# Opening of both Strassen streams widened from two column pairs to three, with new product order, mixer-constant setup and a split FFN tail

A Trainium2 kernel in Tile, reviewed for correctness before it was run.

## The reference

~~~python
import jax, jax.numpy as jnp
from jax import lax
import numpy as np
D_MODEL = 1024
BATCH = 1
SEQ = 1024
DEPTH = 1
CHUNK = 64
GLA_HEADS = 4
GLA_DK = D_MODEL // 2 // GLA_HEADS
GLA_DV = D_MODEL // GLA_HEADS
GLA_QK = GLA_HEADS * GLA_DK
GLA_V = GLA_HEADS * GLA_DV
GLA_GATE_RANK = 16
GLA_TAU = 16.0
SGU_GROUPS = 4
SGU_BLOCK = 128
SGU_WIDTH = D_MODEL
SGU_DG = SGU_WIDTH // SGU_GROUPS
D_FF = -(-8 * D_MODEL // (3 * 256)) * 256
EPS = 1e-6
IN_SPLITS = (GLA_QK, GLA_QK, GLA_V, GLA_V, GLA_GATE_RANK,
             SGU_WIDTH, SGU_WIDTH, D_MODEL, D_MODEL)
D_IN = int(sum(IN_SPLITS))
IN_OFFSETS = tuple(int(o) for o in np.cumsum(IN_SPLITS)[:-1])
kernel_name = "hybrid_gla_sgu_swiglu_sandwich"
def rmsnorm(x, g):
    xf = x.astype(jnp.float32)
    y = xf * lax.rsqrt(jnp.mean(xf * xf, axis=-1, keepdims=True) + EPS)
    return (y * g.astype(jnp.float32)).astype(x.dtype)
def gla_branch(q, k, v, r, a_low, w_gate_up, b_gate, gla_norm):
    B, S, _ = q.shape
    N = S // CHUNK
    f32 = jnp.float32
    def heads(t, d):
        return t.reshape(B, N, CHUNK, GLA_HEADS, d)
    qh = heads(q, GLA_DK).astype(f32) * (GLA_DK ** -0.5)
    kh = heads(k, GLA_DK).astype(f32)
    vh = heads(v, GLA_DV).astype(f32)
    logit = jnp.einsum('bsr,rk->bsk', a_low, w_gate_up) + b_gate
    log_a = heads(jax.nn.log_sigmoid(logit.astype(f32)) / GLA_TAU, GLA_DK)
    cum = jnp.cumsum(log_a, axis=2)
    tot = cum[:, :, -1]
    k_dec = kh * jnp.exp(tot[:, :, None] - cum)
    upd = jnp.einsum('bnchk,bnchv->bnhkv', k_dec, vh)
    decay = jnp.exp(tot)
    def step(state, inp):
        a_c, u_c = inp
        state = a_c[..., None] * state + u_c
        return state, state
    s0 = jnp.zeros((B, GLA_HEADS, GLA_DK, GLA_DV), f32)
    _, states = lax.scan(step, s0, (jnp.moveaxis(decay, 1, 0), jnp.moveaxis(upd, 1, 0)))
    states = jnp.moveaxis(states, 0, 1)
    o = jnp.einsum('bnchk,bnhkv->bnchv', qh, states)
    o = o * lax.rsqrt(jnp.mean(o * o, axis=-1, keepdims=True) + EPS) * gla_norm.astype(f32)
    o = o.reshape(B, S, GLA_V).astype(q.dtype)
    return o * jax.nn.silu(r)
def sgu_branch(u, v, ln_g, ln_b, w_spatial, b_spatial):
    B, S, _ = u.shape
    u = jax.nn.gelu(u)
    vf = jax.nn.gelu(v).reshape(B, S, SGU_GROUPS, SGU_DG).astype(jnp.float32)
    mu = jnp.mean(vf, axis=-1, keepdims=True)
    var = jnp.mean(jnp.square(vf - mu), axis=-1, keepdims=True)
    vn = (vf - mu) * lax.rsqrt(var + EPS) * ln_g.astype(jnp.float32) + ln_b.astype(jnp.float32)
    vn = vn.astype(u.dtype).reshape(B, S // SGU_BLOCK, SGU_BLOCK, SGU_GROUPS, SGU_DG)
    pos = np.arange(SGU_BLOCK)
    mask = (pos[None, :] // CHUNK) <= (pos[:, None] // CHUNK)
    w = jnp.where(mask[None], w_spatial, 0.0)
    mixed = jnp.einsum('gij,bnjgc->bnigc', w, vn) + b_spatial.T[:, :, None]
    return u * mixed.reshape(B, S, SGU_WIDTH)
def setup_inputs(seed: int = 0) -> dict:
    key = jax.random.key(seed)
    ks = jax.random.split(key, 20)
    L = DEPTH
    nrm = jax.random.normal
    def gain(k, shape):
        return 1.0 + 0.05 * nrm(k, shape, jnp.float32)
    return {
        "x": nrm(ks[0], (BATCH, SEQ, D_MODEL), jnp.float32),
        "norm_pre_mix": gain(ks[1], (L, D_MODEL)),
        "w_in": nrm(ks[2], (L, D_MODEL, D_IN), jnp.float32) * D_MODEL ** -0.5,
        "w_gate_up": nrm(ks[3], (L, GLA_GATE_RANK, GLA_QK), jnp.float32) * GLA_GATE_RANK ** -0.5,
        "b_gate": 0.01 * nrm(ks[4], (L, GLA_QK), jnp.float32),
        "gla_norm": gain(ks[5], (L, GLA_HEADS, GLA_DV)),
        "sgu_ln_g": gain(ks[6], (L, SGU_GROUPS, SGU_DG)),
        "sgu_ln_b": 0.02 * nrm(ks[7], (L, SGU_GROUPS, SGU_DG), jnp.float32),
        "w_spatial": nrm(ks[8], (L, SGU_GROUPS, SGU_BLOCK, SGU_BLOCK), jnp.float32) * SGU_BLOCK ** -0.5,
        "b_spatial": 1.0 + 0.02 * nrm(ks[9], (L, SGU_GROUPS, SGU_BLOCK), jnp.float32),
        "w_branch_gla": nrm(ks[10], (L, GLA_V, D_MODEL), jnp.float32) * GLA_V ** -0.5,
        "w_branch_sgu": nrm(ks[11], (L, SGU_WIDTH, D_MODEL), jnp.float32) * SGU_WIDTH ** -0.5,
        "w_out": nrm(ks[12], (L, D_MODEL, D_MODEL), jnp.float32) * D_MODEL ** -0.5,
        "norm_post_mix": gain(ks[13], (L, D_MODEL)),
        "norm_pre_ffn": gain(ks[14], (L, D_MODEL)),
        "w_ffn_in": nrm(ks[15], (L, D_MODEL, 2 * D_FF), jnp.float32) * D_MODEL ** -0.5,
        "w_ffn_out": nrm(ks[16], (L, D_FF, D_MODEL), jnp.float32) * D_FF ** -0.5,
        "norm_post_ffn": gain(ks[17], (L, D_MODEL)),
    }
def reference(x, norm_pre_mix, w_in, w_gate_up, b_gate, gla_norm, sgu_ln_g, sgu_ln_b,
              w_spatial, b_spatial, w_branch_gla, w_branch_sgu, w_out, norm_post_mix,
              norm_pre_ffn, w_ffn_in, w_ffn_out, norm_post_ffn):
    for l in range(DEPTH):
        a = rmsnorm(x, norm_pre_mix[l])
        proj = jnp.einsum('bsd,de->bse', a, w_in[l])
        q, k, v, r, a_low, su, sv, g_gla, g_sgu = jnp.split(proj, IN_OFFSETS, axis=-1)
        y_gla = gla_branch(q, k, v, r, a_low, w_gate_up[l], b_gate[l], gla_norm[l])
        y_sgu = sgu_branch(su, sv, sgu_ln_g[l], sgu_ln_b[l], w_spatial[l], b_spatial[l])
        merged = (jax.nn.sigmoid(g_gla) * jnp.einsum('bsv,vd->bsd', y_gla, w_branch_gla[l])
                  + jax.nn.sigmoid(g_sgu) * jnp.einsum('bsv,vd->bsd', y_sgu, w_branch_sgu[l]))
        mix = jnp.einsum('bsd,de->bse', merged, w_out[l])
        x = x + rmsnorm(mix, norm_post_mix[l])
        h = rmsnorm(x, norm_pre_ffn[l])
        gate, up = jnp.split(jnp.einsum('bsd,df->bsf', h, w_ffn_in[l]), 2, axis=-1)
        y = jnp.einsum('bsf,fd->bsd', jax.nn.silu(gate) * up, w_ffn_out[l])
        x = x + rmsnorm(y, norm_post_ffn[l])
    return x
_drawn_inputs = setup_inputs
def setup_inputs(seed=0):
    import zlib
    import numpy as np
    out = dict(_drawn_inputs(seed))
    spreads = {}
    factors = {}
    for name, (base, spread) in spreads.items():
        noise = np.random.default_rng([zlib.crc32(name.encode()), seed]).standard_normal(out[name].shape)
        drawn = base * np.exp(spread * noise) if base else spread * noise
        out[name] = __import__('jax').numpy.asarray(drawn.astype(out[name].dtype))
    for name, factor in factors.items():
        out[name] = (out[name] * factor).astype(out[name].dtype)
    return out
~~~

## The kernel before

This version passed the check below.

Parts that the change does not touch are left out, as marked.

~~~python
from contextlib import ExitStack
import concourse.bass as bass
import concourse.tile as tile
from concourse import mybir
from concourse.masks import make_identity
from concourse._compat import with_exitstack
F32 = mybir.dt.float32
F32R = mybir.dt.float32r
AF = mybir.ActivationFunctionType
ALU = mybir.AluOpType
PSUM = bass.MemoryType.PSUM
DRAM = bass.MemoryType.DRAM
P = 128
D = 1024
S = 1024
KT = D // P
NT = S // P
HEADS = 4
DK = 128
DV = 256
DFF = 2816
NF = DFF // P
EPS = 1e-6
OQ, OK, OV, OR, OA, OU, OSV, OG1, OG2 = 0, 512, 1024, 2048, 3072, 3088, 4112, 5136, 6160
@with_exitstack
def hybrid_block(ctx, tc, I, out):
# ... lines 27 to 29 left out
    cst = ctx.enter_context(tc.tile_pool(name="cst", bufs=1))
    pa = ctx.enter_context(tc.tile_pool(name="pa", bufs=14))
    pw = ctx.enter_context(tc.tile_pool(name="pw", bufs=4))
    pr = ctx.enter_context(tc.tile_pool(name="pr", bufs=4))
    pl = ctx.enter_context(tc.tile_pool(name="pl", bufs=2))
    px = ctx.enter_context(tc.tile_pool(name="px", bufs=11))
    py = ctx.enter_context(tc.tile_pool(name="py", bufs=2))
    pst = ctx.enter_context(tc.tile_pool(name="pst", bufs=4))
    pm = ctx.enter_context(tc.tile_pool(name="pm", bufs=8))
    ps = ctx.enter_context(tc.tile_pool(name="ps", bufs=4, space=PSUM))
    pt = ctx.enter_context(tc.tile_pool(name="pt", bufs=4, space=PSUM))
    pd = ctx.enter_context(tc.tile_pool(name="pd", bufs=1, space=DRAM))
    def dram(name, shape):
        return pd.tile(shape, F32, tag=name, name=name)
# ... lines 44 to 54 left out
    def big(dt, name):
        return pa.tile([P, 4, 512], dt, tag="A", name=name)
    def slot(name, shape=(P, 1024), dt=F32):
        return px.tile(list(shape), dt, tag="X", name=name)
    def load(name, src, shape=(P, 1024)):
        t = pl.tile(list(shape), F32, tag="L", name=name)
        nc.sync.dma_start(out=t, in_=src)
        return t
    def bank(name):
        return ps.tile([P, 512], F32, tag="mm", name=name)
    def tbank(name):
        return pt.tile([P, 512], F32, tag="tp", name=name)
    def small(name, shape):
        return pm.tile(shape, F32, tag="m", name=name)
    def split(hi, lo, src):
        a = nc.scalar.activation(hi, src, AF.Copy)
        return a, nc.vector.tensor_tensor(out=lo, in0=src, in1=hi, op=ALU.subtract)
    def by4(t):
        return t.rearrange("p (a b) -> p a b", a=4)
    def gain(name):
        return load(f"gain_{name}", I[name][0][None, :].broadcast_to([P, 1024]))
    mhalf = cst.tile([P, 8], F32, name="mhalf")
    nc.gpsimd.memset(mhalf, -0.5)
    ident = cst.tile([P, P], F32, name="ident")
    make_identity(nc, ident)
    def power(rs):
        nc.gpsimd.tensor_tensor(out=rs, in0=rs, in1=mhalf[:, : rs.shape[-1]], op=ALU.pow)
    def rsqrt_mean(ss, n, name):
        rs = small(f"rs_{name}", [P, ss.shape[-1]])
        nc.vector.tensor_scalar(out=rs, in0=ss, scalar1=1.0 / n, scalar2=EPS, op0=ALU.mult, op1=ALU.add)
        power(rs)
        return rs
    def prod3(acc, lh, ll, rh, rl, first, last, onto=False):
        nc.tensor.matmul(acc, lhsT=lh, rhs=rh, start=first, stop=False, skip_group_check=onto)
        nc.tensor.matmul(acc, lhsT=lh, rhs=rl, start=False, stop=False, skip_group_check=onto)
        nc.tensor.matmul(acc, lhsT=ll, rhs=rh, start=False, stop=last, skip_group_check=onto)
    class Background:
        def __init__(self):
            self.tasks = []
        def add(self, gen):
# ... lines 95 to 111 left out
    class Operands:
        def __init__(self, name):
            self.name = name
            self.raw = {}
            self.hl = {}
        def quad(self, r, c):
            if (r, c) not in self.raw:
                self.raw[r, c] = big(F32, f"{self.name}raw{r}{c}")
# ... lines 120 to 125 left out
        def tile(self, row, tt, gains=None):
            r = 1 - tt // 4
            cols = slice((tt % 4) * P, (tt % 4) * P + P)
            for c in range(2):
# ... lines 130 to 135 left out
                for j in range(4):
                    nc.scalar.activation(self.quad(r, c)[:, j, cols], b[:, j * P : (j + 1) * P], AF.Copy,
                                         scale=gains[:, c * 4 + j : c * 4 + j + 1])
        def first(self, tt):
            cols = slice((tt % 4) * P, (tt % 4) * P + P)
            self.put(1, self.raw[0, 0][:, :, cols], cols)
# ... lines 142 to 150 left out
        def rest(self):
# ... lines 152 to 154 left out
            for m in (7, 6, 3):
# ... lines 156 to 162 left out
                for i in range(2):
# ... lines 164 to 167 left out
                        src = s1[:, two[i]]
                        nc.vector.tensor_tensor(out=src, in0=src, in1=a11[:, two[i]], op=ALU.subtract)
                    else:
                        src = s4[i]
                    ins = split(hi[:, two[i]], lo[:, two[i]], src)
                    self.last = ins[1]
                    if m == 7:
                        self.hi7 = ins[0]
            self.raw = {}
    ORDER = (1, 7, 6, 2, 5, 4, 3)
    behind = {}
    class Pair:
        def __init__(self, name, W, c0, c1, done, funcs=(None, None)):
            self.name, self.W, self.c0, self.c1, self.done, self.funcs = name, W, c0, c1, done, funcs
            self.w = {}
            self.raw = None
            self.chain = None
            self.acc = {}
            self.u = self.p5 = None
            self.out = [None, None]
        def fetch(self):
            self.raw = []
            for k in range(2):
                t = pr.tile([P, 4, 256], F32, tag="raw", name=f"raw_{self.name}{k}")
                rows = self.W[k * 512 : (k + 1) * 512, :].rearrange("(k p) c -> p k c", p=P)
                if self.c1 == self.c0 + P:
                    nc.sync.dma_start(out=t, in_=rows[:, :, self.c0 : self.c0 + 256])
                else:
                    nc.sync.dma_start(out=t[:, :, 0:P], in_=rows[:, :, self.c0 : self.c0 + P])
                    nc.sync.dma_start(out=t[:, :, P:256], in_=rows[:, :, self.c1 : self.c1 + P])
                self.raw.append(t)
        def prepare(self, m):
            a, b = self.raw
            w11, w12, w21, w22 = a[:, :, 0:P], a[:, :, P:256], b[:, :, 0:P], b[:, :, P:256]
            tt = nc.vector.tensor_tensor
            if m in (5, 7):
                src = py.tile([P, 4, P], F32, tag="Y", name=f"wsum_{self.name}{m}")
# ... lines 205 to 213 left out
            else:
                src = {1: w11, 2: w21, 3: w22}[m]
            w = pw.tile([P, 2, 4, P], F32R, tag="w", name=f"w_{self.name}{m}")
            split(w[:, 0], w[:, 1], src)
            self.w[m] = w
        def product(self, m, A):
            hi, lo = A.hl[m]
            w = self.w.pop(m)
            base = {2: 1, 4: 7, 3: None if self.p5 else 5}.get(m)
            acc = self.acc[m] = self.acc[base] if base else bank(f"{self.name}_m{m}")
            for k in range(4):
                prod3(acc, w[:, 0, k], w[:, 1, k], hi[:, k], lo[:, k], base is None and k == 0, k == 3, base is not None)
            self.collect(m, acc)
        def collect(self, m, acc):
            tt = nc.vector.tensor_tensor
            def emit(col, half, in0, in1=None):
                if self.out[col] is None:
                    self.out[col] = slot(f"{self.name}_o{col}")
                o = self.out[col][:, half * 512 : half * 512 + 512]
                func = self.funcs[col]
                if in1 is None:
                    self.finish(col, half, o, in0, func or (AF.Copy, 1.0))
                else:
                    tt(out=o, in0=in0, in1=in1, op=ALU.add)
                    if func:
                        self.finish(col, half, o, o, func)
                self.done(self, col, half, o)
            if m == 1:
                self.u = slot(f"{self.name}_u", (P, 2, 512))
                nc.scalar.activation(self.u[:, 0], acc, AF.Copy)
            elif m == 2:
                emit(0, 1, acc)
            elif m == 6:
                u2, u3 = self.u[:, 0], self.u[:, 1]
                tt(out=u2, in0=acc, in1=u2, op=ALU.add)
                tt(out=u3, in0=self.acc[7], in1=u2, op=ALU.add)
                if self.p5:
                    emit(1, 0, u3, self.p5[0])
                    tt(out=self.p5[0], in0=self.p5[0], in1=u2, op=ALU.add)
            elif m == 5:
                if 6 in self.acc:
                    emit(1, 0, acc, self.u[:, 1])
                else:
                    self.p5 = [slot(f"{self.name}_p5", (P, 512))]
                    nc.scalar.activation(self.p5[0], acc, AF.Copy)
            elif m == 4:
                emit(0, 0, acc, self.u[:, 0])
            elif m == 3:
                emit(1, 1, acc, self.p5[0] if self.p5 else self.u[:, 0])
                self.acc = self.u = self.p5 = None
        def finish(self, col, half, o, src, func):
            nc.scalar.activation(o, src, func[0], scale=func[1])
    LEAD = 2
    class Stream:
        def __init__(self, pairs, A, twin):
            self.A = A
            self.todo = []
            self.hold = 11 if twin else 0
            if twin:
                a, b = pairs[:2]
                self.todo += [(p, m) for m in (1, 2, 5, 7, 6, 4, 3) for p in (a, b)]
                pairs = pairs[2:]
            for p in pairs:
                self.todo += [(p, m) for m in ORDER]
            self.extra = lambda at: None
            self.order = []
            for p, _ in self.todo:
                if p not in self.order:
                    self.order.append(p)
            self.at = 0
            self.ready = 0
            self.fetched = 0
        def fetch(self, n):
            while self.fetched < min(n, len(self.order)):
                self.order[self.fetched].fetch()
                self.fetched += 1
        def prepare(self, n):
            while self.ready < min(n, len(self.todo)):
                p, m = self.todo[self.ready]
                self.fetch(self.order.index(p) + 1)
                with tc.issue_after(behind[self.ready].ins) if self.ready in behind else ExitStack():
                    p.prepare(m)
                self.ready += 1
        def run(self, n=None, fill=0):
            end = len(self.todo) if n is None else min(len(self.todo), self.at + n)
            while self.at < end:
# ... lines 300 to 307 left out
    ones = cst.tile([P, 1], F32, name="ones")
    nc.vector.memset(ones, 1.0)
    zero = cst.tile([P, 1], F32, name="zero")
# ... lines 311 to 319 left out
    laterr = cst.tile([P, P], F32R, name="laterr")
    nc.vector.tensor_copy(laterr, later)
    decay = cst.tile([P, HEADS, 2, NT], F32, name="decay")
    vecs = cst.tile([P, 32], F32, name="vecs")
    ln_g, ln_b, gn, g_pfT = (vecs[:, 8 * i : 8 * i + 8] for i in range(4))
    A = Operands("a")
    def norm_tile(tt):
# ... lines 327 to 332 left out
        A.tile(a, tt)
    def store(dst, t):
        nc.gpsimd.dma_start(out=dst, in_=t)
    def to_dram(dst, base):
        def done(p, col, half, o):
            if (col, half) in ((0, 0), (1, 1)):
                store(dst[base + col], p.out[col])
# ... lines 340 to 342 left out
    def kq_done(h):
        def done(p, col, half, o):
            if (col, half) == (1, 1):
                heads[h]["k"], heads[h]["q"] = p.out
                heads[h]["kt"] = bg.add(k_rows(h))
        return done
    def v_done(h):
        def done(p, col, half, o):
            if (col, half) == (1, 1):
                heads[h]["vT"] = p.out
                heads[h]["scan"] = bg.add(scan(h))
        return done
    def r_done(h):
        def done(p, col, half, o):
            if (col, half) in ((0, 0), (1, 1)):
                bg.need(heads[h]["scan"])
                t = load(f"ot_{h}{col}", o_d[h * 2 + col])
                y = p.out[col]
                heads[h][col] = t.rearrange("p (i t) -> p i t", i=2)
                nc.vector.tensor_tensor(out=y, in0=t, in1=y, op=ALU.mult)
            if (col, half) == (1, 1):
                y = [t.rearrange("p (i t) -> p i t", i=2) for t in p.out]
                left_sums(sums_d["yg"], h, [[y[0][:, 0], y[1][:, 0]], [y[0][:, 1], y[1][:, 1]]], heads[h][0],
                          heads[h][1][:, 0])
                for c in range(2):
                    store(sums_d["yg"][2 * c : 2 * c + 2, h].rearrange("i p t -> p i t"), y[c])
        return done
    def sv_done(g):
        def done(p, col, half, o):
            if (col, half) == (1, 1):
                groups[g]["vT"] = p.out
                bg.add(spatial(g))
        return done
    low = {}
    def low_rank_weights():
        wa = pl.tile([P, KT, 32], F32, tag="L", name="wa")
        nc.gpsimd.memset(wa, 0.0)
        nc.gpsimd.dma_start(out=wa[:, :, 0:16], in_=w_in[:, OA : OA + 16].rearrange("(k p) c -> p k c", p=P))
        low["w"] = wa
    def low_rank_sums():
        low["al"] = tbank("al")
        for k in range(KT):
            for j in range(4):
                a = A.raw[1 - j // 2, k // 4][:, k % 4, j % 2 * 256 : j % 2 * 256 + 256]
                nc.tensor.matmul(low["al"][j * 32 : j * 32 + 32, 0:256], lhsT=low["w"][:, k], rhs=a, start=k == 0,
                                 stop=k == KT - 1)
    def low_rank():
        with tc.issue_after(A.last.ins):
            aw = slot("aw", (P, 768))
            al, wg = aw[:, 0:256], aw[:, 256:768]
            bias = small("bias_row", [P, 1])
            nc.vector.tensor_reduce(out=bias, in_=ident[:, 16:P:32], op=ALU.add, axis=mybir.AxisListType.X)
            nc.vector.tensor_scalar(out=al, in0=low["al"][:, 0:256], scalar1=bias, scalar2=None, op0=ALU.add)
        nc.gpsimd.memset(wg, 0.0)
        for j in range(4):
            nc.gpsimd.dma_start(out=wg[j * 32 : j * 32 + 16, :], in_=I["w_gate_up"][0])
            nc.gpsimd.dma_start(out=wg[j * 32 + 16 : j * 32 + 17, :], in_=I["b_gate"][0:1, :])
        vr = slot("vr", (32, P))
# ... lines 401 to 412 left out
    def decays(al, wg):
# ... lines 414 to 417 left out
        def logits(h):
            lgs = [tbank(f"lg_{h}{j}") for j in range(4)]
            first = None
            for i in range(2):
                for j in range(4):
# ... lines 423 to 426 left out
                    if not first:
                        first = mm
                        tc.add_manual_dep(first.ins, free.ins.name,
# ... lines 430 to 485 left out
    def scan(h):
# ... lines 487 to 489 left out
        def rows(half):
            v[half] = slot(f"v_{h}{half}", (P, 4, DV))
            for q in range(2):
# ... lines 493 to 499 left out
                yield
        def update(tt):
            ubs = [tbank(f"u_{h}{tt}{c}") for c in range(2)]
            for j in range(2):
# ... lines 504 to 513 left out
        for p in range(NT // 2):
            tt = 2 * p
            S = [pst.tile([P, DV], F32, tag="st", name=f"st_{h}{p}{i}") for i in range(4)]
# ... lines 517 to 561 left out
    LEFT = {1: 0, 7: 1, 2: 2, 4: 3, 6: 4, 3: 5, 5: 6}
    RIGHT = {6: 0, 5: 1, 4: 2, 7: 3}
# ... lines 564 to 572 left out
    def right_sums(name, dst, W, r0, r1, k):
        op = nc.vector.tensor_tensor
        for h in range(2):
            cols = slice(h * 256, h * 256 + 256)
            e = slot(f"{name}e{k}{h}", (P, 4, 256))
            for i, r in enumerate((r0, r1)):
                src = W[r : r + P, :].rearrange("p (c t) -> p c t", c=2)
                nc.sync.dma_start(out=e[:, 2 * i : 2 * i + 2], in_=src[:, :, cols])
            yield
            op(out=e[:, 3], in0=e[:, 3], in1=e[:, 1], op=ALU.subtract)
            op(out=e[:, 1], in0=e[:, 1], in1=e[:, 0], op=ALU.subtract)
            op(out=e[:, 0], in0=e[:, 3], in1=e[:, 0], op=ALU.add)
            op(out=e[:, 2], in0=e[:, 2], in1=e[:, 0], op=ALU.subtract)
            store(dst[:, k, :, cols].rearrange("i p t -> p i t"), e)
            yield
    def branch_sums(name, W):
        for k in range(4):
            side.add(right_sums(name, sums_d[name], W, 2 * k * P, (2 * k + 1) * P, k))
    def mixer_constants():
        wsp = slot("wsp", (P, 4, P))
        nc.sync.dma_start(out=wsp, in_=I["w_spatial"][0].rearrange("g i j -> i g j"))
        for _ in range(4):
            yield
        wT = cst.tile([P, 4, P], F32, name="wT")
        groups[0]["wT"] = wT
        b = tbank("wspT")
        for g in range(4):
            nc.tensor.transpose(b[:, g * P : (g + 1) * P], wsp[:, g], ident)
        nc.vector.tensor_copy(wT, by4(b))
        nc.vector.memset(wT[64:128, :, 0:64], 0.0)
        yield
        allone = slot("allone", (P, P))
        nc.vector.memset(allone, 1.0)
        rb = tbank("rowsum")
        nc.tensor.matmul(rb, lhsT=allone, rhs=wT.rearrange("p a b -> p (a b)"), start=True, stop=True)
        bsp = slot("bsp", (P, 4, P))
        nc.sync.dma_start(out=bsp, in_=I["b_spatial"][0:1].broadcast_to([P, 4, P]))
        bias = slot("bias", (P, 8, P))
        groups[0]["bias"] = bias
        for ct in range(8):
            g = ct // 2
            nc.vector.scalar_tensor_tensor(out=bias[:, ct], in0=rb[:, g * P : (g + 1) * P],
                                           scalar=ln_b[:, ct : ct + 1], in1=bsp[:, g], op0=ALU.mult, op1=ALU.add)
        yield
    def spatial(g):
        vT = groups[g]["vT"]
        wT, bias = groups[0]["wT"], groups[0]["bias"]
        vns = []
        for half in range(2):
            vn = slot(f"vn_{g}{half}", (P, 4, DV))
            for q in range(2):
                b = tbank(f"st_{g}{half}{q}")
                for j in range(2):
                    tt = half * 4 + q * 2 + j
                    for c in range(2):
                        nc.tensor.transpose(b[:, (j * 2 + c) * P : (j * 2 + c + 1) * P],
                                            vT[c][:, tt * P : (tt + 1) * P], ident)
                mv = small(f"mv_{g}{half}{q}", [P, 2, 2])
                for j in range(2):
                    bs = vn[:, q * 2 + j, 0:6]
                    nc.vector.bn_stats(out=bs, in_=b[:, j * DV : (j + 1) * DV])
                    nc.vector.bn_aggr(out=mv[:, j], in_=bs)
                rs = small(f"rsv_{g}{half}{q}", [P, 2])
                nc.vector.tensor_scalar(out=rs, in0=mv[:, :, 1], scalar1=EPS, scalar2=None, op0=ALU.add)
                power(rs)
# ... lines 638 to 646 left out
        for half in range(2):
# ... lines 648 to 653 left out
            for c in range(2):
# ... lines 655 to 659 left out
                nc.vector.scalar_tensor_tensor(out=by4(y[:, c]), in0=by4(mb), scalar=ln_g[:, ct : ct + 1],
                                               in1=bias[:, ct : ct + 1, :].broadcast_to([P, 4, P]), op0=ALU.mult,
                                               op1=ALU.add)
                yield
            nc.vector.tensor_tensor(out=y, in0=y, in1=ut, op=ALU.mult)
        left_sums(sums_d["ys"], g, [[y[:, 0], y[:, 1]] for y in ys], uts[1], uts[0][:, 0])
        for half in range(2):
            store(sums_d["ys"][half : 4 : 2, g].rearrange("i p t -> p i t"), ys[half])
    def pair(kind, i):
        off, dst, func = {"su": (OU, u_d, AF.Gelu_apprx_tanh), "g1": (OG1, g1_d, AF.Sigmoid),
                          "g2": (OG2, g2_d, AF.Sigmoid), "v": (OV, None, None), "r": (OR, None, AF.Silu),
                          "sv": (OSV, None, AF.Gelu_apprx_tanh), "kq": (OK, None, None)}[kind]
        done = {"kq": kq_done, "v": v_done, "r": r_done, "sv": sv_done}
        d = done[kind](i) if kind in done else to_dram(dst, i * 2)
        if kind == "kq":
            return Pair(f"kq{i}", w_in, OK + i * P, OQ + i * P, d, (None, (AF.Copy, DK ** -0.5)))
        f = func and (func, 1.0)
        return Pair(f"{kind}{i}", w_in, off + i * 256, off + i * 256 + P, d, (f, f))
    plan = [("su", 0), ("su", 1), ("kq", 0), ("v", 0), ("kq", 1), ("v", 1), ("su", 2), ("kq", 2), ("v", 2), ("su", 3),
            ("kq", 3), ("v", 3), ("g1", 0), ("r", 0), ("sv", 0), ("g1", 1), ("r", 1), ("sv", 1), ("g1", 2), ("r", 2),
            ("sv", 2), ("g1", 3), ("r", 3), ("sv", 3), ("g2", 0), ("g2", 1), ("g2", 2), ("g2", 3)]
    stream = Stream([pair(k, i) for k, i in plan], A, True)
    stream.extra = lambda at: side.step(1 if at % 2 else 0)
    xts = {}
    with tc.manual_schedule(engines={mybir.EngineType.SP}):
        g_row = slot("g_row", (1, D))
        nc.sync.dma_start(out=g_row, in_=I["norm_pre_mix"][0:1, :])
        for q in (2, 3, 0, 1):
            xx = pa.tile([P, 2, D], F32, tag="A", name=f"xx_{q}")
            for i in range(2):
                tt = q * 2 + i
                nc.sync.dma_start(out=xx[:, i], in_=x[tt * P : (tt + 1) * P, :])
                xts[tt] = xx[:, i]
                if tt == 7:
                    stream.fetch(1)
                if tt == 1:
                    stream.fetch(2)
    one_row = slot("one_row", (1, P))
    nc.vector.memset(one_row, 1.0)
    g_pre = slot("g_pre")
    for j in range(2):
        b = tbank(f"gb_{j}")
        nc.tensor.matmul(b, lhsT=one_row, rhs=g_row[:, j * 512 : j * 512 + 512], start=True, stop=True)
        nc.vector.tensor_copy(g_pre[:, j * 512 : j * 512 + 512], b)
    for tt in (4, 5, 6, 7):
        norm_tile(tt)
        A.first(tt)
    stream.prepare(4)
    for tt in (0, 1, 2, 3):
        norm_tile(tt)
        A.second(tt)
    low_rank_weights()
    stream.run(4)
    low_rank_sums()
    stream.run(2)
    A.rest()
    stream.run(8)
    heads[0]["decays"] = bg.add(decays(*low_rank()))
    stream.run(28, 2)
    branch_sums("wbs", I["w_branch_sgu"][0])
    branch_sums("wbg", I["w_branch_gla"][0])
    stream.run(42, 2)
    bg.add(mixer_constants())
    stream.run(None, 2)
    bg.drain()
    side.drain()
    w2 = I["w_ffn_out"][0]
    NK = NF // 2
    SEQ = (1, 6, 2, 7, 5, 4, 3)
    T1, T2 = slice(0, 512), slice(512, 1024)
    class Halves:
        def __init__(self, name, n, left, right, swap, first, final, held=1):
            self.name, self.n, self.left, self.right, self.swap = name, n, left, right, swap
            self.first, self.final, self.held = first, final, held
            self.steps = [(m, k0) for m in SEQ for k0 in range(0, n, 2)]
            self.ops = []
            self.C = {}
        def upto(self, count):
            while len(self.ops) < min(count, len(self.steps)):
                m, k0 = self.steps[len(self.ops)]
                n = min(2, self.n - k0)
                ra = load(f"{self.name}ra{m}{k0}", self.left(m, k0, n).rearrange("k p t -> p k t"), (P, n, 512))
                rw = pr.tile([P, n, 512], F32, tag="raw", name=f"{self.name}rw{m}{k0}")
                nc.sync.dma_start(out=rw, in_=self.right(m, k0, n))
                pair = []
                for t, nm in ((ra, "a"), (rw, "w")):
                    o = pa.tile([P, 2, n, 512], F32R, tag="A", name=f"{self.name}{nm}{m}{k0}")
                    split(o[:, 0], o[:, 1], t)
                    pair.append(o)
                self.ops.append(pair)
        def quad(self, r, c):
            if (r, c) not in self.C:
                self.C[r, c] = big(F32, f"{self.name}c{r}{c}")
            return self.C[r, c]
        def gather(self, m, t, acc):
            C = lambda r, c: self.quad(r, c)[:, t]
# ... lines 756 to 764 left out
            elif m == 5:
                tt(out=C(1, 1), in0=acc, in1=C(1, 1), op=ALU.add)
                self.final(self, 1, 1, t, C(1, 1))
            else:
                r, c = (1, 0) if m == 4 else (0, 1)
                tt(out=C(r, c), in0=acc, in1=C(0, 1), op=ALU.add)
                self.final(self, r, c, t, C(r, c))
        def run(self, between=None):
            at = 0
            n = self.n
            group = {}
            for m in SEQ:
                onto = m in (2, 4, 3)
                side = m in (6, 7, 4)
                if not onto:
                    new = bank if side != bool(self.first) else tbank
                    group[side] = [new(f"{self.name}_{m}{t}") for t in range(4)]
                accs = group[side]
                have = {}
                def fmul(k, t):
                    a, w, j = have[k]
                    x, y = (w, a) if self.swap else (a, w)
                    cols = slice(t * P, (t + 1) * P)
                    prod3(accs[t], x[:, 0, j, cols], x[:, 1, j, cols], y[:, 0, j], y[:, 1, j], k == 0 and not onto,
                          k == n - 1, onto)
                cut = n - (self.held if m == 3 else 1)
                for k0 in range(0, n, 2):
                    at += 1
                    self.upto(at + 2)
                    a, w = self.ops[at - 1]
                    for j in range(min(2, n - k0)):
                        have[k0 + j] = (a, w, j)
                        if k0 + j < cut:
                            for t in range(4):
                                fmul(k0 + j, t)
                    if between:
                        between()
                for t in range(4):
                    for k in range(cut, n):
                        fmul(k, t)
                    self.gather(m, t, accs[t])
    def branch(name, wname, W, final, first):
        def left(m, k0, n):
            return sums_d[name][LEFT[m], k0 : k0 + n]
        def right(m, k0, n):
            if m in RIGHT:
                return sums_d[wname][RIGHT[m], k0 : k0 + n].rearrange("k p c -> p k c")
            rows = W.rearrange("(k i p) c -> i p k c", i=2, p=P)[int(m != 1)]
            return rows[:, k0 : k0 + n, T2 if m == 3 else T1]
        return Halves(name, 4, left, right, True, first, final)
    gates = {}
    def gate(name, src, r, c, t):
        if t % 2 == 0:
            g = slot(f"{name}{r}{c}{t}", (P, 2, 512))
            tiles = src[c * 4 + t : c * 4 + t + 2, :, r * 512 : r * 512 + 512]
            nc.sync.dma_start(out=g, in_=tiles.rearrange("k p t -> p k t"))
            gates[name] = g
        return gates[name][:, t % 2]
# ... lines 823 to 838 left out
    def wide_weights(W, rows, j, tag, pools):
        ws = []
        for i in range(0, len(rows), 2):
            raw = pr.tile([P, 2, 512], F32, tag="raw", name=f"raw_{tag}{i}")
            r0 = rows[i] * P
            nc.sync.dma_start(out=raw, in_=W[r0 : r0 + 2 * P, j * 512 : (j + 1) * 512].rearrange("(k p) c -> p k c", p=P))
            for k in range(2):
                pool, tg = pools(rows[i + k])
                w = pool.tile([P, 2, 512], F32R, tag=tg, name=f"w_{tag}{i + k}")
# ... lines 848 to 850 left out
    def scaled_half(mix, ss, acc, j, g):
        cols = slice(j * 512, j * 512 + 512)
        junk = py.tile([P, 512], F32, tag="Y", name="junk")
        nc.scalar.activation(junk, acc, AF.Square, accum_out=ss[:, j : j + 1])
        nc.vector.tensor_tensor(out=mix[:, cols], in0=acc, in1=g[:, cols], op=ALU.mult)
    def both(ss, name):
        nc.vector.tensor_tensor(out=ss[:, 2:3], in0=ss[:, 0:1], in1=ss[:, 1:2], op=ALU.add)
        return rsqrt_mean(ss[:, 2:3], D, name)
# ... lines 859 to 873 left out
    def f_done(i):
        def done(p, col, half, o):
            if (col, half) not in ((0, 0), (1, 1)):
                return
# ... lines 878 to 889 left out
            for n, x in ((0, e), (2, f)):
                store(fs_d[n : n + 2, k].rearrange("i p t -> p i t"), x.rearrange("p (i t) -> p i t", i=2))
        return done
    first_silu = []
    class Gated(Pair):
        def finish(self, col, half, o, src, func):
            if half == 1 and self.first:
                nc.scalar.activation(o, src, AF.Copy)
                def silu():
                    with tc.issue_after(Hs.hi7.ins):
                        nc.scalar.activation(o, o, func[0])
                first_silu.append(silu)
            else:
                nc.scalar.activation(o, src, func[0])
    def gated(i):
        p = Gated(f"f{i}", wf, i * P, DFF + i * P, f_done(i), ((AF.Silu, 1.0), None))
        p.first = i % NK == 0
        return p
    fstream = Stream([gated(i) for k in range(NK) for i in (k, NK + k)], Hs, True)
    mixes = {}
    late = []
    for half, j, fin in ((1, 0, False), (1, 1, True), (0, 1, False), (0, 0, True)):
        w = wo10 if (half, j) == (1, 0) else out_weights(half, j)
        for tt in range(half * 4, half * 4 + 4):
            acc = (tbank if (half, j) == (1, 0) else bank)(f"wo_{tt}{j}")
            c = slice((tt % 4) * P, (tt % 4) * P + P)
            for kt in range(KT):
                hi, lo = mT[kt // 4][half]
                prod3(acc, hi[:, kt % 4, c], lo[:, kt % 4, c], w[kt][:, 0], w[kt][:, 1], kt == 0, kt == KT - 1)
                if kt == 3 and len(late) >= (2 if fin else 1):
                    late.pop(0)()
            if not fin:
                mixes[tt] = (slot(f"mix_{tt}"), small(f"ssm_{tt}", [P, 4]))
            if tt == 3 and fin:
                fstream.prepare(2)
            mix, ss = mixes[tt]
            scaled_half(mix, ss, acc, j, g_pm)
            if fin:
                xt = load(f"xr_{tt}", x[tt * P : (tt + 1) * P, :])
                rs = both(ss, f"pm{tt}")
                nc.vector.scalar_tensor_tensor(out=xt, in0=mix, scalar=rs, in1=xt, op0=ALU.mult, op1=ALU.add)
                store(x1_d[tt], xt)
                nc.scalar.activation(mix, xt, AF.Square, accum_out=ss[:, 3:4])
                rs = rsqrt_mean(ss[:, 3:4], D, f"pf{tt}")
                light = tt in (0, 1, 2)
                if light:
                    nc.scalar.activation(mix, xt, AF.Copy, scale=rs)
                else:
                    last = nc.vector.scalar_tensor_tensor(out=mix, in0=xt, scalar=rs, in1=g_pf, op0=ALU.mult,
                                                          op1=ALU.mult)
                def after(mix=mix, tt=tt, light=light):
                    Hs.tile(mix, tt, g_pfT if light else None)
                    if tt > 3:
                        Hs.first(tt)
                    else:
                        Hs.second(tt)
                late.append(after)
    late.pop(0)()
    late.pop(0)()
    fstream.prepare(4)
    lo5 = Hs.after[1]
    behind.update({4: last, 5: last, 6: lo5, 7: lo5, 8: lo5})
    with tc.manual_schedule(engines={mybir.EngineType.PE}):
        fstream.run(6)
        with tc.issue_after(lo5.ins):
            Hs.rest()
        behind.clear()
        for f in first_silu:
            f()
        fstream.run(8)
    for k in range(NK):
        side.add(right_sums("w2", ws_d, w2, k * P, (NK + k) * P, k))
    fstream.extra = lambda at: side.step(1 if at % 5 in (0, 2) else 0)
    fstream.run()
    side.drain()
    g_po = gain_slot("norm_post_ffn")
    ssys = cst.tile([P, NT, 3], F32, name="ssys")
    def ffn_left(m, k0, n):
        return fs_d[LEFT[m], k0 : k0 + n]
    def ffn_right(m, k0, n):
        if m in RIGHT:
            return ws_d[RIGHT[m], k0 : k0 + n].rearrange("k p c -> p k c")
        r, c = (k0 if m == 1 else NK + k0, T2 if m == 3 else T1)
        return w2[r * P : (r + n) * P, c].rearrange("(k p) c -> p k c", p=P)
    def ffn_final(B, r, c, t, src):
        q = B.quad(r, c)[:, t]
        tt = r * 4 + t
        ss = ssys[:, tt]
        junk = py.tile([P, 512], F32, tag="Y", name="junk")
        nc.scalar.activation(junk, src, AF.Square, accum_out=ss[:, c : c + 1])
        nc.vector.tensor_tensor(out=q, in0=src, in1=g_po[:, c * 512 : c * 512 + 512], op=ALU.mult)
        if (r, c) not in ((1, 0), (0, 1)):
            return
        xt = slot(f"x1_{tt}")
        nc.sync.dma_start(out=xt, in_=x1_d[tt])
        rs = both(ss, f"po{tt}")
        for c in (1, 0):
            cols = slice(c * 512, c * 512 + 512)
            nc.vector.scalar_tensor_tensor(out=xt[:, cols], in0=B.C[r, c][:, t], scalar=rs, in1=xt[:, cols],
                                           op0=ALU.mult, op1=ALU.add)
            if r == 0:
                nc.sync.dma_start(out=out[0, tt * P : (tt + 1) * P, cols], in_=xt[:, cols])
        if r == 1:
            store(out[0, tt * P : (tt + 1) * P, :], xt)
    Halves("fo", NK, ffn_left, ffn_right, False, 0, ffn_final, 7).run()
_INS = ["x", "norm_pre_mix", "w_in", "w_gate_up", "b_gate", "gla_norm", "sgu_ln_g", "sgu_ln_b", "w_spatial",
        "b_spatial", "w_branch_gla", "w_branch_sgu", "w_out", "norm_post_mix", "norm_pre_ffn", "w_ffn_in",
        "w_ffn_out", "norm_post_ffn"]
def kernel(**inputs):
    import numpy as np
    import concourse.bacc as bacc
    from concourse.bass_utils import run_bass_kernel_spmd as run
    nc = bacc.Bacc("TRN2", target_bir_lowering=False, num_devices=1)
    arrays, I = {}, {}
    for n in _INS:
        a = np.ascontiguousarray(inputs[n])
        arrays[f"in_{n}"] = a
        I[n] = nc.dram_tensor(f"in_{n}", a.shape, mybir.dt.from_np(a.dtype), kind="ExternalInput").ap()
    out = nc.dram_tensor("out_0", (1, S, D), F32, kind="ExternalOutput").ap()
# ... lines 1009 to 1013 left out
~~~

## The change

Both streamed projections now open with three column pairs instead of two, so TensorE has nine products that need only the early operands while the remaining operand sums are formed. The third pair stages its raw weights in the load pool, and each of the three takes product 6 in the transpose PSUM pool and keeps product 5 inside its output slot. The mixer constants move to the side queue with less VectorE work. The last FFN tile is finished in two 256-column pieces, with the mean scaling folded into the squares, to shorten the tail.

~~~diff
--- before.py
+++ after.py
@@ -173,9 +173,9 @@
                     self.last = ins[1]
                     if m == 7:
                         self.hi7 = ins[0]
             self.raw = {}
-    ORDER = (1, 7, 6, 2, 5, 4, 3)
+    ORDER = (1, 7, 6, 5, 2, 4, 3)
     behind = {}
     class Pair:
         def __init__(self, name, W, c0, c1, done, funcs=(None, None)):
             self.name, self.W, self.c0, self.c1, self.done, self.funcs = name, W, c0, c1, done, funcs
@@ -184,12 +184,14 @@
             self.chain = None
             self.acc = {}
             self.u = self.p5 = None
             self.out = [None, None]
+            self.trio = False
+            self.pool = (pr, "raw")
         def fetch(self):
             self.raw = []
             for k in range(2):
-                t = pr.tile([P, 4, 256], F32, tag="raw", name=f"raw_{self.name}{k}")
+                t = self.pool[0].tile([P, 4, 256], F32, tag=self.pool[1], name=f"raw_{self.name}{k}")
                 rows = self.W[k * 512 : (k + 1) * 512, :].rearrange("(k p) c -> p k c", p=P)
                 if self.c1 == self.c0 + P:
                     nc.sync.dma_start(out=t, in_=rows[:, :, self.c0 : self.c0 + 256])
                 else:
@@ -219,9 +221,10 @@
         def product(self, m, A):
             hi, lo = A.hl[m]
             w = self.w.pop(m)
             base = {2: 1, 4: 7, 3: None if self.p5 else 5}.get(m)
-            acc = self.acc[m] = self.acc[base] if base else bank(f"{self.name}_m{m}")
+            new = tbank if self.trio and m == 6 else bank
+            acc = self.acc[m] = self.acc[base] if base else new(f"{self.name}_m{m}")
             for k in range(4):
                 prod3(acc, w[:, 0, k], w[:, 1, k], hi[:, k], lo[:, k], base is None and k == 0, k == 3, base is not None)
             self.collect(m, acc)
         def collect(self, m, acc):
@@ -253,9 +256,10 @@
             elif m == 5:
                 if 6 in self.acc:
                     emit(1, 0, acc, self.u[:, 1])
                 else:
-                    self.p5 = [slot(f"{self.name}_p5", (P, 512))]
+                    self.out[1] = slot(f"{self.name}_o1")
+                    self.p5 = [self.out[1][:, 512:1024]]
                     nc.scalar.activation(self.p5[0], acc, AF.Copy)
             elif m == 4:
                 emit(0, 0, acc, self.u[:, 0])
             elif m == 3:
@@ -264,17 +268,18 @@
         def finish(self, col, half, o, src, func):
             nc.scalar.activation(o, src, func[0], scale=func[1])
     LEAD = 2
     class Stream:
-        def __init__(self, pairs, A, twin):
+        def __init__(self, pairs, A):
             self.A = A
-            self.todo = []
-            self.hold = 11 if twin else 0
-            if twin:
-                a, b = pairs[:2]
-                self.todo += [(p, m) for m in (1, 2, 5, 7, 6, 4, 3) for p in (a, b)]
-                pairs = pairs[2:]
-            for p in pairs:
+            self.hold = 17
+            trio = pairs[:3]
+            for p in trio:
+                p.trio = True
+            trio[2].pool = (pl, "L")
+            self.todo = [(p, m) for part in (trio[:2], trio[2:]) for m in (1, 2) for p in part]
+            self.todo += [(p, m) for m in (5, 7, 6, 4, 3) for p in trio]
+            for p in pairs[3:]:
                 self.todo += [(p, m) for m in ORDER]
             self.extra = lambda at: None
             self.order = []
             for p, _ in self.todo:
@@ -374,9 +379,9 @@
                 bg.add(spatial(g))
         return done
     low = {}
     def low_rank_weights():
-        wa = pl.tile([P, KT, 32], F32, tag="L", name="wa")
+        wa = slot("wa", (P, KT, 32))
         nc.gpsimd.memset(wa, 0.0)
         nc.gpsimd.dma_start(out=wa[:, :, 0:16], in_=w_in[:, OA : OA + 16].rearrange("(k p) c -> p k c", p=P))
         low["w"] = wa
     def low_rank_sums():
@@ -588,33 +593,35 @@
     def branch_sums(name, W):
         for k in range(4):
             side.add(right_sums(name, sums_d[name], W, 2 * k * P, (2 * k + 1) * P, k))
     def mixer_constants():
-        wsp = slot("wsp", (P, 4, P))
+        both_in = slot("wsp", (P, 8, P))
+        wsp, bsp = both_in[:, 0:4], both_in[:, 4:8]
         nc.sync.dma_start(out=wsp, in_=I["w_spatial"][0].rearrange("g i j -> i g j"))
-        for _ in range(4):
+        nc.sync.dma_start(out=bsp, in_=I["b_spatial"][0:1].broadcast_to([P, 4, P]))
+        allone = py.tile([P, P], F32, tag="Y", name="allone")
+        nc.gpsimd.memset(allone, 1.0)
+        for _ in range(2):
             yield
         wT = cst.tile([P, 4, P], F32, name="wT")
         groups[0]["wT"] = wT
         b = tbank("wspT")
         for g in range(4):
             nc.tensor.transpose(b[:, g * P : (g + 1) * P], wsp[:, g], ident)
-        nc.vector.tensor_copy(wT, by4(b))
+        nc.scalar.activation(wT, by4(b), AF.Copy)
         nc.vector.memset(wT[64:128, :, 0:64], 0.0)
         yield
-        allone = slot("allone", (P, P))
-        nc.vector.memset(allone, 1.0)
         rb = tbank("rowsum")
         nc.tensor.matmul(rb, lhsT=allone, rhs=wT.rearrange("p a b -> p (a b)"), start=True, stop=True)
-        bsp = slot("bsp", (P, 4, P))
-        nc.sync.dma_start(out=bsp, in_=I["b_spatial"][0:1].broadcast_to([P, 4, P]))
+        nc.scalar.activation(wsp, by4(rb), AF.Copy)
+        yield
         bias = slot("bias", (P, 8, P))
         groups[0]["bias"] = bias
         for ct in range(8):
-            g = ct // 2
-            nc.vector.scalar_tensor_tensor(out=bias[:, ct], in0=rb[:, g * P : (g + 1) * P],
-                                           scalar=ln_b[:, ct : ct + 1], in1=bsp[:, g], op0=ALU.mult, op1=ALU.add)
-        yield
+            nc.vector.scalar_tensor_tensor(out=bias[:, ct], in0=wsp[:, ct // 2], scalar=ln_b[:, ct : ct + 1],
+                                           in1=bsp[:, ct // 2], op0=ALU.mult, op1=ALU.add)
+            if ct % 4 == 3:
+                yield
     def spatial(g):
         vT = groups[g]["vT"]
         wT, bias = groups[0]["wT"], groups[0]["bias"]
         vns = []
@@ -677,9 +684,9 @@
         return Pair(f"{kind}{i}", w_in, off + i * 256, off + i * 256 + P, d, (f, f))
     plan = [("su", 0), ("su", 1), ("kq", 0), ("v", 0), ("kq", 1), ("v", 1), ("su", 2), ("kq", 2), ("v", 2), ("su", 3),
             ("kq", 3), ("v", 3), ("g1", 0), ("r", 0), ("sv", 0), ("g1", 1), ("r", 1), ("sv", 1), ("g1", 2), ("r", 2),
             ("sv", 2), ("g1", 3), ("r", 3), ("sv", 3), ("g2", 0), ("g2", 1), ("g2", 2), ("g2", 3)]
-    stream = Stream([pair(k, i) for k, i in plan], A, True)
+    stream = Stream([pair(k, i) for k, i in plan], A)
     stream.extra = lambda at: side.step(1 if at % 2 else 0)
     xts = {}
     with tc.manual_schedule(engines={mybir.EngineType.SP}):
         g_row = slot("g_row", (1, D))
@@ -708,19 +715,19 @@
     for tt in (0, 1, 2, 3):
         norm_tile(tt)
         A.second(tt)
     low_rank_weights()
-    stream.run(4)
+    stream.fetch(3)
+    stream.run(6)
     low_rank_sums()
-    stream.run(2)
+    stream.run(3)
     A.rest()
-    stream.run(8)
+    stream.run(11)
     heads[0]["decays"] = bg.add(decays(*low_rank()))
-    stream.run(28, 2)
+    stream.run(22, 2)
     branch_sums("wbs", I["w_branch_sgu"][0])
+    side.add(mixer_constants())
     branch_sums("wbg", I["w_branch_gla"][0])
-    stream.run(42, 2)
-    bg.add(mixer_constants())
     stream.run(None, 2)
     bg.drain()
     side.drain()
     w2 = I["w_ffn_out"][0]
@@ -780,14 +787,14 @@
                     new = bank if side != bool(self.first) else tbank
                     group[side] = [new(f"{self.name}_{m}{t}") for t in range(4)]
                 accs = group[side]
                 have = {}
-                def fmul(k, t):
+                def fmul(k, t, part=slice(0, 512)):
                     a, w, j = have[k]
                     x, y = (w, a) if self.swap else (a, w)
                     cols = slice(t * P, (t + 1) * P)
-                    prod3(accs[t], x[:, 0, j, cols], x[:, 1, j, cols], y[:, 0, j], y[:, 1, j], k == 0 and not onto,
-                          k == n - 1, onto)
+                    prod3(accs[t][:, part], x[:, 0, j, cols], x[:, 1, j, cols], y[:, 0, j, part], y[:, 1, j, part],
+                          k == 0 and not onto, k == n - 1, onto)
                 cut = n - (self.held if m == 3 else 1)
                 for k0 in range(0, n, 2):
                     at += 1
                     self.upto(at + 2)
@@ -799,8 +806,17 @@
                                 fmul(k0 + j, t)
                     if between:
                         between()
                 for t in range(4):
+                    if self.held > 1 and (m, t) == (3, 3):
+                        for h in range(2):
+                            part = slice(h * 256, h * 256 + 256)
+                            for k in range(cut, n):
+                                fmul(k, t, part)
+                            nc.vector.tensor_tensor(out=self.quad(0, 1)[:, t, part], in0=accs[t][:, part],
+                                                    in1=self.quad(0, 1)[:, t, part], op=ALU.add)
+                            self.final(self, 0, 1, t, self.quad(0, 1)[:, t], h)
+                        continue
                     for k in range(cut, n):
                         fmul(k, t)
                     self.gather(m, t, accs[t])
     def branch(name, wname, W, final, first):
@@ -902,11 +918,11 @@
             else:
                 nc.scalar.activation(o, src, func[0])
     def gated(i):
         p = Gated(f"f{i}", wf, i * P, DFF + i * P, f_done(i), ((AF.Silu, 1.0), None))
-        p.first = i % NK == 0
+        p.first = i % NK == 0 or i == 1
         return p
-    fstream = Stream([gated(i) for k in range(NK) for i in (k, NK + k)], Hs, True)
+    fstream = Stream([gated(i) for k in range(NK) for i in (k, NK + k)], Hs)
     mixes = {}
     late = []
     for half, j, fin in ((1, 0, False), (1, 1, True), (0, 1, False), (0, 0, True)):
         w = wo10 if (half, j) == (1, 0) else out_weights(half, j)
@@ -924,9 +940,13 @@
                 fstream.prepare(2)
             mix, ss = mixes[tt]
             scaled_half(mix, ss, acc, j, g_pm)
             if fin:
-                xt = load(f"xr_{tt}", x[tt * P : (tt + 1) * P, :])
+                if tt in (2, 3):
+                    xt = slot(f"xr_{tt}")
+                    nc.sync.dma_start(out=xt, in_=x[tt * P : (tt + 1) * P, :])
+                else:
+                    xt = load(f"xr_{tt}", x[tt * P : (tt + 1) * P, :])
                 rs = both(ss, f"pm{tt}")
                 nc.vector.scalar_tensor_tensor(out=xt, in0=mix, scalar=rs, in1=xt, op0=ALU.mult, op1=ALU.add)
                 store(x1_d[tt], xt)
                 nc.scalar.activation(mix, xt, AF.Square, accum_out=ss[:, 3:4])
@@ -945,19 +965,20 @@
                         Hs.second(tt)
                 late.append(after)
     late.pop(0)()
     late.pop(0)()
+    fstream.fetch(3)
     fstream.prepare(4)
     lo5 = Hs.after[1]
-    behind.update({4: last, 5: last, 6: lo5, 7: lo5, 8: lo5})
+    behind.update({4: last, 5: last, 6: last, 7: last, 8: lo5, 9: lo5, 10: lo5, 11: lo5})
     with tc.manual_schedule(engines={mybir.EngineType.PE}):
-        fstream.run(6)
+        fstream.run(9)
         with tc.issue_after(lo5.ins):
             Hs.rest()
         behind.clear()
         for f in first_silu:
             f()
-        fstream.run(8)
+        fstream.run(12)
     for k in range(NK):
         side.add(right_sums("w2", ws_d, w2, k * P, (NK + k) * P, k))
     fstream.extra = lambda at: side.step(1 if at % 5 in (0, 2) else 0)
     fstream.run()
@@ -970,20 +991,30 @@
         if m in RIGHT:
             return ws_d[RIGHT[m], k0 : k0 + n].rearrange("k p c -> p k c")
         r, c = (k0 if m == 1 else NK + k0, T2 if m == 3 else T1)
         return w2[r * P : (r + n) * P, c].rearrange("(k p) c -> p k c", p=P)
-    def ffn_final(B, r, c, t, src):
+    def ffn_final(B, r, c, t, src, piece=None):
         q = B.quad(r, c)[:, t]
         tt = r * 4 + t
         ss = ssys[:, tt]
         junk = py.tile([P, 512], F32, tag="Y", name="junk")
-        nc.scalar.activation(junk, src, AF.Square, accum_out=ss[:, c : c + 1])
-        nc.vector.tensor_tensor(out=q, in0=src, in1=g_po[:, c * 512 : c * 512 + 512], op=ALU.mult)
-        if (r, c) not in ((1, 0), (0, 1)):
+        part = slice(0, 512) if piece is None else slice(piece * 256, piece * 256 + 256)
+        acc = 2 if piece == 1 else c
+        nc.scalar.activation(junk[:, part], src[:, part], AF.Square, scale=1.0 / 32, accum_out=ss[:, acc : acc + 1])
+        done = (r, c) in ((1, 0), (0, 1)) and piece != 0
+        if done:
+            rs = small(f"rs_po{tt}", [P, 1])
+            nc.vector.tensor_scalar(out=rs, in0=ss[:, acc : acc + 1], scalar1=ss[:, 1 - c : 2 - c], scalar2=EPS,
+                                    op0=ALU.add, op1=ALU.add)
+            power(rs)
+        nc.vector.tensor_tensor(out=q[:, part], in0=src[:, part], in1=g_po[:, c * 512 : c * 512 + 512][:, part],
+                                op=ALU.mult)
+        if piece == 0:
+            nc.vector.tensor_tensor(out=ss[:, 0:1], in0=ss[:, 0:1], in1=ss[:, 1:2], op=ALU.add)
+        if not done:
             return
         xt = slot(f"x1_{tt}")
         nc.sync.dma_start(out=xt, in_=x1_d[tt])
-        rs = both(ss, f"po{tt}")
         for c in (1, 0):
             cols = slice(c * 512, c * 512 + 512)
             nc.vector.scalar_tensor_tensor(out=xt[:, cols], in0=B.C[r, c][:, t], scalar=rs, in1=xt[:, cols],
                                            op0=ALU.mult, op1=ALU.add)
~~~

## The check

The check is the build for the chip, then a run in the instruction-level simulator with its race detector on. The run must end, and the outputs must be finite and agree with the reference within bounds. The ways it can end:

A. it passes
B. a data race: two accesses to the same memory (SBUF, PSUM or DRAM) that nothing orders, a PSUM bank conflict among them
C. a semaphore race: a wait that different increments can meet, or an increment or clear that is not ordered with a wait and can change what the wait sees
D. deadlock or hang: instructions wait on each other for ever, whether the build finds the cycle, the simulator stops, or the run times out
E. NaN or inf turns up in an output or on the way
F. wrong values: finite, but they differ from the reference by more than the check allows
G. a read of memory that was never written or still holds another tile's data, or an access out of bounds
H. the build refuses the kernel: no space, an operand or instruction that the hardware rules do not allow, or a check of the builder such as low-precision accumulation
I. the chip stops the program with an error

## The review, before the run

**`mm` PSUM banks (4).** In the trio, products 1 and 2 share a bank, and product 5 is copied out at once. Products a7, b7 and c7 hold three banks until products 4. Product 6 goes to `tbank`, where `al` holds one of four slots, so three remain for a6, b6 and c6. Product 3 opens a fresh bank because `p5` is set. The steady order 1,7,6,5 uses exactly four banks, and the next pair's product 1 can take the one freed by 6. Safe.

**X slots (11).** Each trio pair needs `u`, `o0` and `o1`, which is nine slots. `wa` is one slot more until `low_rank_sums` reads it. If `s4` in `rest()` takes two more after that, the total is eleven, which is tight but closes. Later, `bias` lives alongside the scans, one slot more than before at that point.

**`p5` inside `out[1]`.** The upper half holds P5, then P5+U2, and is then added in place with `acc`. `emit(1, 0, ...)` writes only the lower half. Values are right.

**Raw slots.** Pairs a and b use four `raw` slots and c uses both `L` slots. `wa` and the `xr` tiles of tt 2 and 3 moved out of `L`. `hold = 17` is one before a3 (index 18), the same relation as 11 to 12 before.

**Y slots (2): the place that deserves the least trust.** `prepare` takes `py.tile(... tag="Y" ...)` for m in (5, 7). Products 6 and 4 take no Y tile of their own. The weight sums form a chain: T3 = w22−w12, then T2 = T3+w11, then T4 = w21−T2.

`self.chain` suggests that product 7's Y tile is updated in place and stays live until 4 is split. Those lines are not shown. However, in the steady order 5 still needs w11 and w12 after 6, so T2 cannot simply overwrite the raw weights.

On that reading the old opening held two chains, a7 and b7, in exactly two slots. The new todo is a7,b7,c7,a6,b6,c6,a4,..., which needs three.
- c7's first write of Y waits for a7's tile, which is released only after a4's split.
- a4's split writes a `w` tile, and `w` tiles are first written in code order, so it follows c7's.
- c7's `w` tile needs c7's Y sum.

That is a closed cycle, and reordering other work cannot open it. `py` still has `bufs=2`, and only the raw pool of the third pair was redirected. If product 6 instead stored T2 outside Y, a6's add could release a7's tile early and the cycle would vanish.

`allone` also sits in Y from its memset to the row-sum matmul. Beside a chain and a product-5 sum that is a third claimant, at least a stall.

**Mixer constants.** The side queue starts at product 42 with one step per two products. If the queue runs in order, four `right_sums` take 16 steps and the constants 6, ending near product 85. `spatial(0)` is added at product index 104. `wsp` is reused for row sums only after its transposes, and Tile orders that. Safe.

**FFN tail.** `scale=1.0 / 32` gives squares over 1024. For the split tile, piece 0 goes to column 1 and is folded into column 0. Piece 1 goes to column 2, and `rs` is taken from columns 2 and 0. The unsplit cases use `1 - c`. All correct.

The split matmuls write one half of a bank while VectorE reads the other. The Trainium skill's PSUM page says different addresses in the same bank and quadrant still collide, but Tile serialises a same-bank pair of two engines within one tile. `start` is False and product 5 wrote all columns, so accumulation holds.

**Deferred Silu.** `p.first` covers pairs 0, 11 and 1, exactly the trio. `run(9)` contains all three products 2, and the deferred activations come before `run(12)`. The `behind` indices match todo positions 4 to 11.

Chances: A 34, B 3, C 1, D 50, E 1, F 4, G 3, H 3, I 1.

Forecast: D

## The result

The version deadlocked.

~~~text
DeadlockException: Deadlock detected!
Tile wsum_kq07_604 (needed by I-605, InstTensorTensor from kernel.py::207) is waiting for a slot of tag 'Y' of pool 'py' (bufs=2); all of that tag's slots are held by wsum_su07_528, wsum_su17_548.
Tile raw_kq10_890 (needed by I-891, InstDMACopy from kernel.py::198) is waiting for a slot of tag 'raw' of pool 'pr' (bufs=4); all of that tag's slots are held by raw_su01_138, raw_su11_145, raw_v00_762, raw_v01_764.
Tile ones_rows_838 (needed by I-839, InstMemset from kernel.py::414) is waiting for a slot of tag 'X' of pool 'px' (bufs=11); all of that tag's slots are held by aw_817, kq0_o0_473, kq0_o1_566, kq0_u_454, su0_o0_417, su0_o1_526, su0_u_385, su1_o0_434, su1_o1_546, su1_u_400, vr_830.
If the tiles on a line above must be live at the same time, raise bufs= for their tag or give some of them another tag.
  line 1040, in kernel: with tile.TileContext(nc, schedule_with_timeline_sim=True) as tc:
~~~

## The repair

A later version passed the same check. Against the failing version:

~~~diff
--- before.py
+++ after.py
@@ -197,19 +197,19 @@
                 else:
                     nc.sync.dma_start(out=t[:, :, 0:P], in_=rows[:, :, self.c0 : self.c0 + P])
                     nc.sync.dma_start(out=t[:, :, P:256], in_=rows[:, :, self.c1 : self.c1 + P])
                 self.raw.append(t)
         def prepare(self, m):
             a, b = self.raw
             w11, w12, w21, w22 = a[:, :, 0:P], a[:, :, P:256], b[:, :, 0:P], b[:, :, P:256]
             tt = nc.vector.tensor_tensor
             if m in (5, 7):
-                src = py.tile([P, 4, P], F32, tag="Y", name=f"wsum_{self.name}{m}")
+                src = w12 if self.trio and m == 7 else py.tile([P, 4, P], F32, tag="Y", name=f"wsum_{self.name}{m}")
                 tt(out=src, in0=(w12, w22)[m == 7], in1=(w11, w12)[m == 7], op=ALU.subtract)
                 if m == 7:
                     self.chain = src
             elif m == 6:
                 src = self.chain
                 tt(out=src, in0=src, in1=w11, op=ALU.add)
             elif m == 4:
                 src = self.chain
                 tt(out=src, in0=w21, in1=src, op=ALU.subtract)
~~~

## Why

**Code order.** The first stream's trio is su0, su1 and kq0, the first three entries of `plan`. The new list puts products 1, 2 of su0 and su1 at positions 0–3 and those of kq0 at 4–5. Then `for m in (5, 7, 6, 4, 3) for p in trio` puts product 5 at 6–8, product 7 at 9–11, product 6 at 12–14 and product 4 at 15–17.

**How long a Y tile lives.** At m = 7, `prepare` takes a tile of tag `Y`, writes w22 − w12 into it and keeps it as `self.chain`. Products 6 and 4 update the same tile, as the context lines of the repair show. The tile is released only after the split for product 4. So the tiles taken at 9 and 10 live until 15 and 16, and position 11 asks for a third while `py` has `bufs=2`.

**The cycle.** The holders `wsum_su07_528` and `wsum_su17_548` stand before the waiter `wsum_kq07_604` in code order. The waiter needs one of them released.
- The release of su0's tile needs the split at 15, which writes a tile of tag `w`.
- Tiles of one tag are first written in code order, so that write follows kq0's `w` tile of position 11.
- kq0's `w` tile is split from `wsum_kq07_604`, which has no slot.

Su1's tile, whose last split is at 16, is caught in the same way. The previous opening had only two chains, at a7 and b7, in two slots.

**A detail in the report.** `raw_su00` and `raw_su10` are absent from the `raw` holders, while both raw tiles of v0 have slots. The last readers of those two tiles are the adds of product 6 (`in1=w11`). So those in-place adds apparently went ahead, and the tiles were still held for the later splits.

**The other two lines are consequences.**
- `raw_kq10_890` comes later in code than its holders. The su0 and su1 holders are last read for product 3 (w22), at positions 18 and 19. V0's products start at 21. All of these lie behind position 11.
- `ones_rows_838` comes after 20 products have been requested (6 + 3 + 11). Its eleven holders are `aw`, `vr` and three slots for each trio pair. None of the trio's nine slots can come free before product 4 of its pair, at positions 15 to 17.

**The repair.** Only the line `src = w12 if self.trio and m == 7 else py.tile(...)` changed. Trio chains now live in the pair's own raw tile, so the trio takes `Y` only for product 5, whose tile is free again after its own split. Overwriting w12 is sound: the trio runs 5 before 7, and after 7 it reads only w11, w21, w22 and the chain. The `self.trio` condition is needed because the steady `ORDER` runs 7 before 5, and 5 still reads w12.

This is a cure, since the third claimant no longer exists. The other two waits no longer end in a deadlock, without any change to `px` or `pr`. The second stream uses the same class and order and gets the same remedy.

**Not settled.** Raising `py` to three buffers, as the tool suggests, is not run, and no run shows whether SBUF has room for it. The report has no line for tag `w`, so that link rests on the first-write order rule.

## On a chip

Nothing would reach a chip. The tool raised the exception during the build, at the `tile.TileContext` line, because the scheduler could not give the third `Y` tile a slot. This rests on the tool message; no chip run is shown.

## The review in hindsight

The review was right in both letter and place. The deciding step was to list the new order "a7,b7,c7,a6,b6,c6,a4,..." against two `Y` slots and then close the loop: "a4's split writes a `w` tile, and `w` tiles are first written in code order, so it follows c7's." The one unseen link, that product 7's tile stays live in place until product 4, was marked as an inference from `self.chain`. The repair's context lines confirm it.

There is one real gap. The X count considered `wa` and `s4` beside the trio's nine slots and called eleven "tight but closes". It did not count `aw` and `vr`, which are visible in `low_rank()` and also bring the trio's nine to eleven. The report lists exactly those eleven, with `ones_rows` waiting. That line is not the cause, because the repair touches no X slot and passes.

The side remark that `allone` is a third claimant on `Y` played no part: it is not among the holders, and the passing version keeps it there.

## What to carry to other kernels

When more work items are interleaved by stage instead of run one after another, count every tile that lives from an early stage to a late one, once per item, against its tag's `bufs`. Here three items with a tile held from product 7 to product 4 met two slots. Then check whether the instruction that releases a holder writes another tag whose first writes must follow the waiter's, because that turns a stall into a cycle. A buffer whose contents are dead in the new order can hold the long-lived value, but only where that order holds, and its own slot may then be held longer, so recount its tag too.
